# A change to a kernel

A Trainium2 kernel in Tile. Each change is traced through the code before it is run; then its result is given, and at the end why.

## The inputs

From the reference program:

~~~python
D_MODEL = 1024
BATCH = 1
SEQ = 2048
DEPTH = 1
DEC_BATCH = 1
DEC_SEQ = 512
PAST_LEN = 128
D_MIX = D_MODEL
D_RWKV = D_MIX // 2
D_ATTN = D_MIX - D_RWKV
RWKV_HEAD = 64
N_RWKV_HEADS = D_RWKV // RWKV_HEAD
ATTN_HEAD = 64
N_ATTN_HEADS = D_ATTN // ATTN_HEAD
DECAY_LORA = 64
ICLR_LORA = 64
RWKV_COLS = 4 * D_RWKV + DECAY_LORA + ICLR_LORA
ATTN_COLS = 4 * D_ATTN
D_IN = RWKV_COLS + ATTN_COLS
N_DIR = 2
GRID_W = 64
NA_ROWS = 8
NA_COLS = 16
RMS_EPS = 1e-6
LNX_EPS = 64e-5
kernel_name = 'hybrid_rwkv7_natten2d_encoder'
_first_inputs = setup_inputs
_narrow_inputs = setup_inputs
~~~

The reference program's inputs, by name, type and shape:

~~~text
x_prompt: float32 [1, 2048, 1024]
x_sample: float32 [1, 512, 1024]
norm_g: float32 [1, 1024]
w_in: float32 [1, 1024, 4224]
shift_mu: float32 [1, 2176]
w0: float32 [1, 2, 512]
w_up: float32 [1, 2, 64, 512]
a0: float32 [1, 2, 512]
a_up: float32 [1, 2, 64, 512]
k_k: float32 [1, 512]
k_a: float32 [1, 512]
r_k: float32 [1, 8, 64]
lnx_g: float32 [1, 512]
lnx_b: float32 [1, 512]
q_norm_g: float32 [1, 64]
k_norm_g: float32 [1, 64]
rpb: float32 [1, 8, 15, 31]
w_out: float32 [1, 1024, 1024]
~~~

## The kernel

This version passes the check below. Parts that the changes do not touch are left out, as marked.

~~~python
import numpy as np
import concourse.bass as bass
import concourse.bass_isa as bass_isa
import concourse.tile as tile
from concourse import mybir
F32 = mybir.dt.float32
F32R = mybir.dt.float32r
F16 = mybir.dt.float16
I32 = mybir.dt.int32
AF = mybir.ActivationFunctionType
ALU = mybir.AluOpType
AX = mybir.AxisListType
PSUM = bass.MemoryType.PSUM
DRAM = bass.MemoryType.DRAM
NTOK = 2560
NTILE = 20
HALF_C = 0.5 * float(np.exp(-0.5))
LN_2_14 = float(14.0 * np.log(2.0))
NEG = -1.0e30
IN_NAMES = [
    "x", "wr", "wa", "wo", "ng", "mu", "up", "w0", "a0", "kk", "ka", "rk", "lg", "lb", "gq", "gk",
    "b_top", "b_mid", "b_bot", "b_smp", "ident", "mask", "sgn", "smask", "blk",
]
def tile_order():
    t = np.arange(NTOK).reshape(5, 8, 4, 16).transpose(0, 2, 1, 3)
    return t.reshape(-1)
def score_masks():
    s = np.arange(64)[:, None]
    t = np.arange(64)[None, :]
    before = (s < t).astype(np.float32)
    upto = {0: (s <= t).astype(np.float32), 1: ((63 - s) >= t).astype(np.float32)}
    out = np.zeros((2, 128, 128), np.float32)
    for d in range(2):
        out[d, :64, :64] = before
        out[d, :64, 64:] = -upto[d]
        out[d, 64:, :64] = before
        out[d, 64:, 64:] = upto[d]
    return np.ascontiguousarray(out.transpose(1, 0, 2))
# ... lines 39 to 43 left out
    for name, (r0, k0, nr, rows) in kinds.items():
        per = []
        for ct in range(4):
# ... lines 47 to 60 left out
def layouts(inp):
# ... lines 62 to 66 left out
        for part in (1, 0, 2, 3):
# ... lines 68 to 73 left out
    res = {
# ... lines 75 to 81 left out
        "gq": np.tile(a["q_norm_g"][0], 2)[:, None], "gk": np.tile(a["k_norm_g"][0], 2)[:, None],
# ... lines 83 to 85 left out
        "smask": np.tile(np.concatenate([np.zeros(1), np.ones(64)]).astype(np.float32), (128, 8)),
# ... lines 87 to 91 left out
    def __init__(self, buf, steps, arr, dt):
        self.buf, self.steps, self.arr, self.dt = buf, steps, arr, dt
    @property
    def shape(self):
        return self.arr.shape
    def __getitem__(self, idx):
        return Ref(self.buf, self.steps + (lambda a: a[idx],), self.arr[idx], self.dt)
    def first_partition(self):
        return (self.arr.ctypes.data - self.buf.arr.ctypes.data) // self.buf.arr.strides[0]
    def rearrange(self, pat, **sizes):
        return Ref(self.buf, self.steps + (lambda a: a.rearrange(pat, **sizes),), view_rearrange(self.arr, pat, sizes),
                   self.dt)
    def to_broadcast(self, shape):
        shape = list(shape)
        return Ref(self.buf, self.steps + (lambda a: a.to_broadcast(shape),), np.broadcast_to(self.arr, shape), self.dt)
    def bitcast(self, dt):
        return Ref(self.buf, self.steps + (lambda a: a.bitcast(dt),), self.arr, dt)
    def real(self):
        a = self.buf.real()[:]
        for f in self.steps:
            a = f(a)
        return a
# ... lines 114 to 141 left out
    def __init__(self, make, shape, dt, psum, prior):
        super().__init__(self, (), np.empty(shape, np.dtype("V%d" % mybir.dt.size(dt))), dt)
        self.make, self.psum, self.prior, self.tile = make, psum, prior, None
        self.wrote, self.read, self.before, self.closed = [], [], [], False
    def real(self):
        if self.tile is None:
            self.tile = self.make()
        return self.tile
class Plan:
    ENGINES = ("tensor", "vector", "scalar", "gpsimd", "sync")
    NOTICE = {"tensor": {"tensor": 0.0, "vector": 0.2, "scalar": 0.2, "gpsimd": 0.2, "sync": 0.19},
# ... lines 153 to 156 left out
    def __init__(self, tc):
        self.tc, self.ops, self.boost = tc, [], 0
    def pool(self, bufs=1, **kw):
        return PlanPool(self, self.tc.alloc_tile_pool(bufs=bufs, **kw), kw.get("space") == PSUM, bufs)
    def engine(self, name):
        return PlanEngine(self, name)
    def add(self, eng, call, args, kw):
        out = kw["out"] if "out" in kw else args[0]
        writes = [a for a in (out, kw.get("accum_out")) if isinstance(a, Ref)]
# ... lines 166 to 194 left out
    def cost(eng, call, out, reads, kw):
# ... lines 196 to 214 left out
        return (0.068 + n * (0.00104 if two or psum else 0.00052) + (0.061 if n > 1 else 0) * pointers)
    def run(self):
        import heapq
        ops = self.ops
# ... lines 219 to 229 left out
        dma = 0.0
        def release(op):
            t = max([0.0] + [q.end + self.NOTICE[q.eng][op.eng] for q in op.deps if q.end is not None])
            heapq.heappush(future[op.eng], (t, op.prio, op.n, op))
# ... lines 234 to 238 left out
        while left:
# ... lines 240 to 248 left out
            if best is None:
                raise RuntimeError("the plan's buffers wait for each other")
            start, e = best
            queue = ready[e]
# ... lines 253 to 278 left out
class ArrayClock:
    WINDOW = 4096 / 1200.0
    def __init__(self):
        self.fast, self.window, self.work = False, 0, {}
    def advance(self, start):
        w = int(start / self.WINDOW)
        while self.window < w:
            busy = self.work.pop(self.window, 0.0) / self.WINDOW
            self.fast = busy >= (0.41 if self.fast else 0.77)
            self.window += 1
    def wants_full(self, start):
        self.advance(start)
        if not self.fast:
            return True
        left = (self.window + 1) * self.WINDOW - start
        return self.work.get(self.window, 0.0) + 0.45 * left < 0.43 * self.WINDOW
    def run(self, start, op):
        self.advance(start)
        if op.args[0].first_partition():
            return 0.055
        cost, rows = op.cost * (1 if self.fast else 2), op.args[1].shape[0]
        x, end = start, start + cost
        while x < end:
            w = int(x / self.WINDOW + 1e-9)
            y = min(end, (w + 1) * self.WINDOW)
            self.work[w] = self.work.get(w, 0.0) + (y - x) * rows / 128.0
            x = y if y > x else end
        return cost
def same(a, b):
    return a.shape == b.shape and a.strides == b.strides and a.ctypes.data == b.ctypes.data
def overlap(a, b):
    try:
        return np.shares_memory(a, b, max_work=300)
    except np.exceptions.TooHardError:
        return True
class Op:
    __slots__ = ("gid", "n", "eng", "call", "args", "kw", "cost", "prio", "deps", "users", "left", "start", "end",
                 "done")
    def __init__(self, n, eng, call, args, kw, cost, prio):
        self.n, self.eng, self.call, self.args, self.kw, self.cost, self.prio = n, eng, call, args, kw, cost, prio
        self.deps, self.users, self.left, self.end, self.done = set(), [], 0, None, False
    def full(self):
        return self.args[1].shape[0] == 128 and not self.args[0].first_partition()
    def bytes(self):
        return next(a.arr.nbytes for a in self.args if isinstance(a, Ref))
    def issue(self, nc):
        real = lambda a: a.real() if isinstance(a, Ref) else a
        getattr(getattr(nc, self.eng), self.call)(*[real(a) for a in self.args],
                                                  **{k: real(v) for k, v in self.kw.items()})
class PlanEngine:
    def __init__(self, plan, name):
        self.plan, self.name = plan, name
    def __getattr__(self, call):
        return lambda *args, **kw: self.plan.add(self.name, call, args, kw)
class PlanPool:
    def __init__(self, plan, pool, psum, bufs):
        self.plan, self.pool, self.psum, self.bufs, self.turns = plan, pool, psum, bufs, {}
    def tile(self, shape, dt, name, tag=None, bufs=None):
        tag, bufs = tag or name, bufs or self.bufs
        turn = self.turns.setdefault(tag, [])
        b = Buf(lambda: self.pool.tile(shape, dt, tag=tag, name=name, bufs=bufs), shape, dt, self.psum,
                turn[-bufs] if len(turn) >= bufs else None)
        turn.append(b)
        return b
    def release(self):
        self.pool.release()
def encoder_layer(tc, x, wr, wa, wo, ng, mu, up, w0, a0, kk, ka, rk, lg, lb, gq, gk,
                  b_top, b_mid, b_bot, b_smp, ident, mask, sgn, smask, blk, y):
    plan = Plan(tc)
    T, V, S, G, D = (plan.engine(e) for e in Plan.ENGINES)
    biases = [b_top, b_mid, b_mid, b_bot, b_smp]
    cst = plan.pool(name="cst", bufs=1)
    dr = plan.pool(name="dr", bufs=1, space=DRAM)
    ps = plan.pool(name="ps", bufs=2, space=PSUM)
    def bank(tag, n=512):
        return ps.tile([128, n], F32, tag=tag, name=tag)
    def const(src, shape, name):
        t = cst.tile(shape, F32, name=name)
        D.dma_start(t, src)
        return t
    idt = const(ident, [128, 128], "idt")
    ngt = const(ng, [128, 8], "ngt")
    mut = const(mu, [128, 17], "mut")
    ang = cst.tile([128, 8], F32, name="ang")
    V.scalar_tensor_tensor(out=ang, in0=ngt, scalar=-1.0, in1=ngt, op0=ALU.mult, op1=ALU.max)
    hmu = cst.tile([128, 17], F32, name="hmu")
    omu = cst.tile([128, 17], F32, name="omu")
    V.tensor_scalar(out=hmu, in0=mut, scalar1=0.5, scalar2=None, op0=ALU.mult)
    V.tensor_scalar(out=omu, in0=mut, scalar1=-1.0, scalar2=1.0, op0=ALU.mult, op1=ALU.add)
    def dram(shape, name, dt=F32):
        return dr.tile(shape, dt, name=name)
    zl = [dram([128, 512], f"zl{b}") for b in range(5)]
    zrk = [[dram([2, 128, 512], f"zrk{p}_{b}") for b in range(5)] for p in range(4)]
    zvg = [[dram([2, 128, 512], f"zvg{p}_{b}") for b in range(5)] for p in range(4)]
    vtok = [[dram([2, 512, 128], f"vtok{p}_{b}") for b in range(5)] for p in range(4)]
    ssd = [[dram([2, 8, 2, 64], f"ssd{p}_{b}") for b in range(5)] for p in range(4)]
    qtd = [[dram([128, 512], f"qtd{b}_{p}") for p in range(4)] for b in range(5)]
    vad = dram([NTOK, 512], "vad")
    sgd = [dram([4, 128, 512], f"sgd{b}") for b in range(5)]
    xd = [dram([2, 128, 8, 512], f"xd{b}", F16) for b in range(5)]
    mixd = [[dram([128, 128], f"mix{i}_{k}") for k in range(8)] for i in range(NTILE)]
    def rsqrt(pool, v, n, tag):
        r = pool.tile([128, n], F32, tag="rsr" + tag, name="rsq_r")
        t = pool.tile([128, n], F32, tag="rst" + tag, name="rsq_t")
        V.tensor_scalar(out=r[:].bitcast(I32), in0=v[:].bitcast(I32), scalar1=1, scalar2=-1,
                        op0=ALU.logical_shift_right, op1=ALU.bitwise_xor)
        V.tensor_scalar(out=r[:].bitcast(I32), in0=r[:].bitcast(I32), scalar1=0x5F3759E0, scalar2=None, op0=ALU.add)
        for _ in range(4):
            V.tensor_tensor(out=t, in0=r, in1=r, op=ALU.mult)
            V.tensor_tensor(out=t, in0=t, in1=v, op=ALU.mult)
            V.tensor_scalar(out=t, in0=t, scalar1=-0.5, scalar2=1.5, op0=ALU.mult, op1=ALU.add)
            V.tensor_tensor(out=r, in0=r, in1=t, op=ALU.mult)
        return r
    def natural(ap):
        return ap.rearrange("p (r t c) -> p t r c", t=4, c=16)
    def tiled(ap):
        return ap.rearrange("p (t r c) -> p t r c", t=4, c=16)
    def wprep(pool, src, n, tag, stage=2, keep=2):
        w = pool.tile([128, 8, n], F32, tag=tag + "w", name="w_" + tag, bufs=stage)
        D.dma_start(w, src)
        am = pool.tile([128, 8], F32, tag=tag + "am", name="am")
        V.tensor_reduce(out=am, in_=w, op=ALU.max, axis=AX.X, apply_absolute_value=True)
        V.tensor_tensor(out=am, in0=am, in1=ang, op=ALU.mult)
        m1 = pool.tile([128, 4], F32, tag=tag + "m", name="m1", bufs=keep + 1)
        V.tensor_reduce(out=m1[:, 0:1], in_=am, op=ALU.max, axis=AX.X)
        G.partition_all_reduce(m1[:, 1:2], m1[:, 0:1], 128, bass_isa.ReduceOp.max)
        V.tensor_scalar(out=m1[:, 1:2], in0=m1[:, 1:2], scalar1=1e-20, scalar2=None, op0=ALU.max)
        V.reciprocal(m1[:, 2:3], m1[:, 1:2])
        gs = pool.tile([128, 8], F32, tag=tag + "gs", name="gs")
        V.tensor_scalar(out=gs, in0=ngt, scalar1=m1[:, 2:3], scalar2=2.0 ** 14, op0=ALU.mult, op1=ALU.mult)
        V.tensor_scalar(out=m1[:, 3:4], in0=m1[:, 1:2], scalar1=2.0 ** -24, scalar2=None, op0=ALU.mult)
        V.tensor_tensor(out=w, in0=w, in1=gs[:, :, None].to_broadcast([128, 8, n]), op=ALU.mult)
        hi = pool.tile([128, 8, n], F16, tag=tag + "h", name="hi_" + tag, bufs=keep)
        lo = pool.tile([128, 8, n], F16, tag=tag + "l", name="lo_" + tag, bufs=keep)
        S.copy(out=hi, in_=w)
        G.tensor_tensor(out=lo, in0=w, in1=hi, op=ALU.subtract)
        return hi, lo, m1
    xpool = plan.pool(name="xpool", bufs=1)
    xh = [xpool.tile([128, 8, 512], F16, name=f"xh{b}") for b in range(5)]
    xl = [xpool.tile([128, 8, 512], F16, name=f"xl{b}") for b in range(5)]
    apool = plan.pool(name="apool", bufs=1)
    kT = apool.tile([128, 4, NTOK], F32, name="kT")
    vsc = apool.tile([128, 2], F32, name="vsc")
    p1 = plan.pool(name="p1", bufs=2)
    if True:
        gqt = p1.tile([128, 1], F32, name="gqt", bufs=1)
        gkt = p1.tile([128, 1], F32, name="gkt", bufs=1)
        D.dma_start(gqt, gq)
        D.dma_start(gkt, gk)
        gq8 = p1.tile([128, 1], F32, name="gq8", bufs=1)
        V.tensor_scalar(out=gq8, in0=gqt, scalar1=0.125, scalar2=None, op0=ALU.mult)
        for b in range(5):
            xt = [None] * 4
            ss = p1.tile([128, 4], F32, tag="ss", name="ss")
            for j in range(4):
                xt[j] = p1.tile([128, 1024], F32, tag="xt", name="xt", bufs=4)
                D.dma_start(xt[j], x[4 * b + j])
                jk = p1.tile([128, 1024], F32, tag="jk", name="jk", bufs=1)
                S.activation(out=jk, in_=xt[j], func=AF.Square, accum_out=ss[:, j:j + 1])
            V.tensor_scalar(out=ss, in0=ss, scalar1=1.0 / 1024, scalar2=1e-6, op0=ALU.mult, op1=ALU.add)
            rs = rsqrt(p1, ss, 4, "x")
            V.tensor_scalar(out=rs, in0=rs, scalar1=1024.0, scalar2=None, op0=ALU.mult)
            for j in range(4):
                V.tensor_scalar(out=xt[j], in0=xt[j], scalar1=rs[:, j:j + 1], scalar2=None, op0=ALU.mult)
            for k in range(8):
                pt = bank("tr")
                for j in range(4):
                    T.transpose(pt[:, j * 128:(j + 1) * 128], xt[j][:, k * 128:(k + 1) * 128], idt)
                S.copy(out=xh[b][:, k], in_=pt)
                V.tensor_tensor(out=xl[b][:, k], in0=pt, in1=xh[b][:, k], op=ALU.subtract)
            D.dma_start(xd[b][0], xh[b])
            D.dma_start(xd[b][1], xl[b])
        for gi, kind, e in [(g, kd, e) for g, kd in ((1, "k"), (2, "v"), (0, "q"), (3, "g")) for e in range(2)]:
            hi, lo, m1 = wprep(p1, wa[gi, e], 256, "wa")
            if kind == "v":
                V.tensor_scalar(out=vsc[:, e:e + 1], in0=m1[:, 1:2], scalar1=2.0 ** -6, scalar2=None, op0=ALU.mult)
            if kind == "g":
                hs = p1.tile([128, 1], F32, tag="hs", name="hs")
                V.tensor_scalar(out=hs, in0=m1[:, 3:4], scalar1=0.5, scalar2=None, op0=ALU.mult)
            ec = slice(256 * e, 256 * e + 256)
            for b in range(5):
                if kind in "kq":
                    z = p1.tile([128, 4, 256], F32, tag="z", name="z", bufs=2)
                    ss = p1.tile([128, 16], F32, tag="ssq", name="ssq")
                for j in range(4):
                    pa = bank("acc", n=256)
                    n = 0
                    for wt, xx in ((lo, xh), (hi, xl), (hi, xh)):
                        for k in range(8):
                            T.matmul(pa, xx[b][:, k, j * 128:(j + 1) * 128], wt[:, k], start=n == 0, stop=n == 23)
                            n += 1
                    if kind in "kq":
                        S.activation(out=z[:, j], in_=pa, func=AF.Copy, scale=m1[:, 3:4])
                        sq = p1.tile([128, 256], F32, tag="sq", name="sq")
                        G.tensor_tensor(out=sq, in0=z[:, j], in1=z[:, j], op=ALU.mult)
                        V.tensor_reduce(out=ss[:, j * 4:j * 4 + 4], in_=sq[:].rearrange("p (h d) -> p h d", d=64),
                                        op=ALU.add, axis=AX.X)
                    elif kind == "v":
                        vt = p1.tile([128, 256], F32, tag="gz", name="vt", bufs=3)
                        S.activation(out=vt, in_=pa, func=AF.Copy, scale=2.0 ** -19)
                        dst = vad[b * 512:(b + 1) * 512, ec].rearrange("(r t c) e -> t r c e", t=4, c=16)
                        D.dma_start(dst[j], vt)
                    else:
                        gz = p1.tile([128, 256], F32, tag="gz", name="gz", bufs=3)
                        th = p1.tile([128, 256], F32, tag="sq", name="gth")
                        S.activation(out=gz, in_=pa, func=AF.Copy, scale=m1[:, 3:4])
                        S.activation(out=th, in_=pa, func=AF.Tanh, scale=hs)
                        V.scalar_tensor_tensor(out=gz, in0=th, scalar=1.0, in1=gz, op0=ALU.add, op1=ALU.mult)
                        D.dma_start(sgd[b][j][:, ec], gz)
                if kind in "kq":
                    V.tensor_scalar(out=ss, in0=ss, scalar1=1.0 / 64, scalar2=1e-6, op0=ALU.mult, op1=ALU.add)
                    rs = rsqrt(p1, ss, 16, "n")
                    zv = z[:].rearrange("p j (h d) -> p (j h) d", d=64)
                    V.tensor_tensor(out=zv, in0=zv, in1=rs[:, :, None].to_broadcast([128, 16, 64]), op=ALU.mult)
                    for p in range(2):
                        pt = bank("tr")
                        for j in range(4):
                            T.transpose(pt[:, j * 128:(j + 1) * 128], z[:, j, p * 128:(p + 1) * 128], idt)
                        if kind == "q":
                            qt = p1.tile([128, 512], F32, tag="qt", name="qt")
                            S.activation(out=qt, in_=pt, func=AF.Copy, scale=gq8)
                            D.dma_start(qtd[b][2 * e + p], qt)
                        else:
                            S.activation(out=natural(kT[:, 2 * e + p, b * 512:(b + 1) * 512]), in_=tiled(pt[:]),
                                         func=AF.Copy, scale=gkt)
    print("phase 1", plan.run())
    p1.release()
    kkt = cst.tile([128, 4], F32, name="kkt")
    D.dma_start(kkt, kk)
    bkt = cst.tile([128, 128], F32, name="bkt")
    D.dma_start(bkt, blk)
    pool_keep = [5]
    def rwkv_weights(pool, gi):
        hi, lo, m1 = wprep(pool, wr[gi], 128, "wr", 1, pool_keep[0])
        return {"gi": gi, "p": (gi - 1) // 4, "part": "krvg"[(gi - 1) % 4] if gi else "l", "hi": hi, "lo": lo, "m1": m1}
    def rwkv_block(pool, take, W, b, xhb, xlb):
        pa = take()
        n = 0
        for wt, xx in (("lo", xhb), ("hi", xlb), ("hi", xhb)):
            for k in range(8):
                T.matmul(pa, W[wt][:, k], xx[:, k], start=n == 0, stop=n == 23)
                n += 1
        ub = pool.tile([128, 514], F32, tag="ub", name="ub", bufs=6)
        S.activation(out=natural(ub[:, 1:513]), in_=tiled(pa[:]), func=AF.Copy, scale=W["m1"][:, 3:4])
        last = W.pop("last", None)
        if last is None:
            G.memset(ub[:, 0:1], 0.0)
        else:
            G.tensor_copy(ub[:, 0:1], last[:, 512:513])
            G.tensor_copy(last[:, 513:514], ub[:, 1:2])
            shifted(pool, take, W, b - 1, last)
        if b < 3:
            W["last"] = ub
        else:
            G.memset(ub[:, 513:514], 0.0)
            shifted(pool, take, W, b, ub)
    def shifted(pool, take, W, b, ub):
        gi, p, part = W["gi"], W["p"], W["part"]
        temp = lambda shape, name: pool.tile(shape, F32, tag="sm", name=name, bufs=4)
        sm = temp([128, 512], "sm")
        G.tensor_tensor(out=sm, in0=ub[:, 0:512], in1=ub[:, 2:514], op=ALU.add)
        z = temp([128, 512], "zz")
        S.activation(out=z, in_=ub[:, 1:513], func=AF.Copy, scale=omu[:, gi:gi + 1])
        V.scalar_tensor_tensor(out=z, in0=sm, scalar=hmu[:, gi:gi + 1], in1=z, op0=ALU.mult, op1=ALU.add)
        if part == "l":
            S.activation(out=z[0:64], in_=z[0:64], func=AF.Tanh)
            D.dma_start(zl[b], z)
        elif part == "k":
# ... lines 547 to 551 left out
            s2 = pool.tile([2, 2, 512], F32, tag="ssq2", name="s2", bufs=1)
            for d in range(2):
                dst = s2[:, d].rearrange("p (c s) -> p c s", s=64)
                V.tensor_copy(dst[:, :, ::-1] if d else dst, pq[0:2].rearrange("p (c s) -> p c s", s=64))
                D.dma_start(ssd[p][b][d].rearrange("c h t -> h c t"), dst)
        elif part == "r":
            D.dma_start(zrk[p][b][0], z)
        elif part == "v":
            D.dma_start(zvg[p][b][0], z)
            for d in range(2):
# ... lines 562 to 567 left out
                for j in range(4):
                    T.transpose(pt[:, j * 128:(j + 1) * 128], z[:, j * 128:(j + 1) * 128], idt)
                vt = temp([128, 4, 128], "vt2")
                S.copy(out=vt[:].rearrange("p j d -> p (j d)"), in_=pt)
                D.dma_start(vtok[p][b][d].rearrange("(j s) d -> s j d", s=128), vt)
        else:
            th = temp([128, 512], "gth2")
            S.activation(out=th, in_=z, func=AF.Tanh, scale=0.5)
            V.scalar_tensor_tensor(out=z, in0=th, scalar=1.0, in1=z, op0=ALU.add, op1=ALU.mult)
            D.dma_start(zvg[p][b][1], z)
    p2 = plan.pool(name="p2", bufs=2)
    p3 = plan.pool(name="p3", bufs=2)
    def attention():
        for ct in range(4):
            w0c = (0, 8, 24, 32)[ct]
            vb = {}
            def vblock(g):
                if g not in vb:
                    st = p3.tile([128, 512], F32, tag="vst", name="vst", bufs=1)
                    src = vad[g * 256:(g + 1) * 256].rearrange("(r c) e -> r c e", c=64)
                    D.dma_start(st, src[:, w0c:w0c + 32])
                    h = p3.tile([128, 512], F16, tag="vh", name="vh", bufs=5)
                    l = p3.tile([128, 512], F16, tag="vl", name="vl", bufs=5)
                    S.copy(out=h, in_=st)
                    G.tensor_tensor(out=l, in0=st, in1=h, op=ALU.subtract)
                    vb[g] = (h, l)
                return vb[g]
            for rb in range(5):
                g0, ng_ = ((0, 3), (1, 4), (3, 4), (5, 3), (8, 2))[rb]
                nk = ng_ * 128
                blocks = [vblock(g0 + i) for i in range(ng_)]
                qt = p3.tile([128, 4, 128], F32, tag="qt", name="aqt")
                for p in range(4):
                    D.dma_start(qt[:, p], qtd[rb][p][:, ct * 128:(ct + 1) * 128])
                sg = p3.tile([128, 512], F32, tag="sg", name="asg", bufs=1)
                D.dma_start(sg, sgd[rb][ct])
                po = bank("o")
                sums = p3.tile([128, 8], F32, tag="sums", name="sums")
                for h in range(8):
                    l0, hp = (h % 2) * 64, h // 2
                    sc = bank("sc")
                    keys = kT[l0:l0 + 64, hp, g0 * 256:(g0 + ng_) * 256].rearrange("p (r c) -> p r c", c=64)
                    T.matmul(sc[:, 0:nk], qt[l0:l0 + 64, hp], keys[:, :, w0c:w0c + 32], start=True, stop=True)
                    bt = p3.tile([128, 512], F32, tag="bt", name="bt", bufs=3)
                    D.dma_start(bt[:, 0:nk], biases[rb][ct, h])
                    m = p3.tile([128, 2], F32, tag="m", name="m", bufs=4)
                    V.tensor_tensor_reduce(out=bt[:, 0:nk], in0=sc[:, 0:nk], in1=bt[:, 0:nk], scale=1.0, scalar=-3e38,
                                           op0=ALU.add, op1=ALU.max, accum_out=m[:, 0:1])
                    V.tensor_scalar(out=m[:, 1:2], in0=m[:, 0:1], scalar1=-1.0, scalar2=LN_2_14,
                                    op0=ALU.mult, op1=ALU.add)
                    pe = p3.tile([128, 512], F32, tag="pe", name="pe")
                    S.activation(out=pe[:, 0:nk], in_=bt[:, 0:nk], func=AF.Exp, bias=m[:, 1:2],
                                 accum_out=sums[:, h:h + 1])
                    pt = bank("tr")
                    for i in range(ng_):
                        T.transpose(pt[:, i * 128:(i + 1) * 128], pe[:, i * 128:(i + 1) * 128], idt)
                    ph = p3.tile([128, 512], F16, tag="ph", name="ph")
                    pl = p3.tile([128, 512], F16, tag="pl", name="pl")
                    S.copy(out=ph[:, 0:nk], in_=pt[:, 0:nk])
                    V.tensor_tensor(out=pl[:, 0:nk], in0=pt[:, 0:nk], in1=ph[:, 0:nk], op=ALU.subtract)
                    n = 0
                    for i in range(ng_):
                        vh, vl = blocks[i]
                        cs = slice(i * 128, (i + 1) * 128)
                        for pp, vv in ((pl, vh), (ph, vl), (ph, vh)):
                            T.matmul(po[:, h * 64:(h + 1) * 64], pp[:, cs], vv[:, h * 64:(h + 1) * 64],
                                     start=n == 0, stop=n == 3 * ng_ - 1)
                            n += 1
                V.reciprocal(sums, sums)
                for e in range(2):
                    V.tensor_scalar(out=sums[:, 4 * e:4 * e + 4], in0=sums[:, 4 * e:4 * e + 4], scalar1=vsc[:, e:e + 1],
                                    scalar2=None, op0=ALU.mult)
                o = p3.tile([128, 512], F32, tag="o", name="ao")
                V.tensor_tensor(out=o[:].rearrange("p (h d) -> p h d", d=64),
                                in0=po[:].rearrange("p (h d) -> p h d", d=64),
                                in1=sums[:, :, None].to_broadcast([128, 8, 64]), op=ALU.mult)
                G.tensor_tensor(out=o, in0=o, in1=sg, op=ALU.mult)
                pt = bank("tr")
                for i in range(4):
                    T.transpose(pt[:, i * 128:(i + 1) * 128], o[:, i * 128:(i + 1) * 128], idt)
                mx = p3.tile([128, 4, 128], F32, tag="o", name="amx")
                S.copy(out=mx[:].rearrange("p i q -> p (i q)"), in_=pt)
                for i in range(4):
                    D.dma_start(mixd[4 * rb + ct][4 + i], mx[:, i])
    attention()
    Ws = [rwkv_weights(p2, gi) for gi in range(5)]
    for b in (4, 0, 1, 2, 3):
        for W in Ws:
            rwkv_block(p2, lambda: bank("acc"), W, b, xh[b], xl[b])
    print("phase 2", plan.run())
    p3.release()
    p2.release()
    apool.release()
    xpool.release()
    ps.release()
    ps3 = plan.pool(name="ps3", bufs=2, space=PSUM)
    c3 = plan.pool(name="c3", bufs=1)
    NJ, NAK, RK, NY = 4, 1, 2, 3
    p4 = plan.pool(name="p4", bufs=2)
    def bank3(tag="acc"):
        return ps3.tile([128, 512], F32, tag=tag, name="b_" + tag, bufs={"z": 2, "u": 2, "acc": 2, "inv": 1, "in": 1}[tag])
    def const3(src, shape, name):
        t = c3.tile(shape, F32, name=name)
        D.dma_start(t, src)
        return t
    w0t = const3(w0, [128, 8], "w0t")
# ... lines 674 to 682 left out
        V.tensor_scalar(out=t, in0=t, scalar1=0.5, scalar2=None, op0=ALU.mult)
    oka = c3.tile([128, 4], F32, name="oka")
    V.tensor_scalar(out=oka, in0=kat, scalar1=-1.0, scalar2=1.0, op0=ALU.mult, op1=ALU.add)
    rkb = c3.tile([128, 4, 128], F32, name="rkb")
    for p in range(4):
        V.tensor_scalar(out=rkb[:, p], in0=bkt, scalar1=rkt[:, p:p + 1], scalar2=None, op0=ALU.mult)
    s2s = []
    for i in range(2):
        t = c3.tile([128, 8, 65], F32, name=f"s2_{i}")
        G.memset(t[:, :, 0:1], 0.0)
        s2s.append(t)
    sts = [[], []]
    for d in range(2):
        for i in range(3):
            t = c3.tile([128, 128], F32, name=f"st{d}_{i}")
            G.memset(t, 0.0)
            sts[d].append(t)
    turn = [0, 0]
    bd = [[dram([2, 128, 512], f"bd{p}_{b}") for b in range(5)] for p in range(4)]
    yd = [[dram([128, 512], f"yd{p}_{b}") for b in range(5)] for p in range(4)]
    steps = []
    for p in range(4):
        steps.append((p, (4, 4)))
        for i in range(4):
            steps.append((p, (i, 3 - i)))
    cnt = [0]
    ydone, state = set(), {}
    chunks = lambda ap: ap.rearrange("p (c s) -> p c s", s=64)
    def prep(p, d, b):
        J = {"p": p, "d": d, "b": b, "first": b in ((0, 4), (3, 4))[d]}
        rt = p4.tile([128, 8, 64], F32, tag="rt", name="rt", bufs=RK)
        kt = p4.tile([128, 8, 64], F32, tag="kt", name="kt", bufs=RK)
        upt = p4.tile([128, 128], F32, tag="upt", name="upt")
        D.dma_start(upt, up[:, d, p * 128:(p + 1) * 128])
        lw = p4.tile([128, 512], F32, tag="lw", name="lw", bufs=1)
# ... lines 718 to 720 left out
        i = 4 * d + p
        pw = bank3()
        T.matmul(pw, upt[0:64], lw[0:64], start=True, stop=True)
        s2 = s2s[cnt[0] % 2]
        cnt[0] += 1
        S.activation(out=s2[:, :, 1:65], in_=chunks(pw[:]), func=AF.Tanh, scale=0.5, bias=w0t[:, i:i + 1])
        pb = bank3()
        T.matmul(pb, upt[64:128], lw[64:128], start=True, stop=True)
        tha = p4.tile([128, 8, 64], F32, tag="tha", name="tha", bufs=1)
        S.activation(out=tha, in_=chunks(pb[:]), func=AF.Tanh, scale=0.5, bias=a0t[:, i:i + 1])
        V.tensor_scalar(out=s2[:, :, 1:65], in0=s2[:, :, 1:65], scalar1=1.0, scalar2=None, op0=ALU.add)
        Em = p4.tile([128, 8, 65], F32, tag="Em", name="Em", bufs=1)
        flat = Em[:].rearrange("p c s -> p (c s)")
        V.tensor_tensor_scan(flat, smt, s2[:].rearrange("p c s -> p (c s)"), 0.0, ALU.mult, ALU.add)
        E = p4.tile([128, 8, 65], F32, tag="E", name="E", bufs=1)
        S.activation(out=E[:].rearrange("p c s -> p (c s)"), in_=flat, func=AF.Exp, scale=HALF_C)
        S.activation(out=flat, in_=flat, func=AF.Exp, scale=-HALF_C)
        J["g"] = gt = p4.tile([128, 8], F32, tag="gt", name="gt", bufs=6)
        G.tensor_copy(gt, Em[:, :, 64])
        J["QR"] = QR = p4.tile([128, 8, 2, 64], F32, tag="QR", name="QR", bufs=NJ)
        AK = p4.tile([128, 8, 2, 64], F32, tag="AK", name="AK", bufs=NAK)
        K = AK[:, :, 1, ::-1] if d else AK[:, :, 1]
        S.activation(out=QR[:, :, 0], in_=kt[:, :, ::-1] if d else kt, func=AF.Copy, scale=kkt[:, p:p + 1])
        V.scalar_tensor_tensor(out=AK[:, :, 0], in0=tha[:, :, ::-1] if d else tha, scalar=1.0, in1=QR[:, :, 0],
                               op0=ALU.add, op1=ALU.mult)
        S.activation(out=tha, in_=tha, func=AF.Identity, scale=kat[:, p:p + 1], bias=oka[:, p:p + 1])
# ... lines 747 to 758 left out
        J["SC"] = SC = p4.tile([128, 8, 2, 128], F32, tag="SC", name="SC", bufs=NJ)
        both = lambda ap: ap.rearrange("p a s -> p (a s)")
# ... lines 761 to 769 left out
        J["AT"] = AT = p4.tile([128, 8, 128], F32, tag="AT", name="AT", bufs=NJ)
# ... lines 771 to 776 left out
    def inverse(jobs):
        p = jobs[0]["p"]
        ad = dr.tile([64, 1024], F32, tag="ad", name="ad", bufs=2)
        units = lambda ap: ap.rearrange("p c h t -> p (c h) t")
# ... lines 781 to 785 left out
        mt = p4.tile([64, 32, 32], F32, tag="mt", name="mt", bufs=1)
        D.dma_start(mt[:].rearrange("p s t -> p (s t)"), ad)
        rs = p4.tile([64, 32], F32, tag="rs", name="rs")
        for d, J in enumerate(jobs):
            D.dma_start(rs[32 * d:32 * d + 32], ssd[p][J["b"]][d].rearrange("c h (k t) -> (c h k) t", t=32))
        V.tensor_scalar(out=rs, in0=rs, scalar1=1e-24, scalar2=2.0, op0=ALU.max, op1=ALU.mult)
        V.reciprocal(rs, rs)
        nrs = p4.tile([64, 32], F32, tag="nrs", name="nrs")
        V.tensor_scalar(out=nrs, in0=rs, scalar1=-1.0, scalar2=None, op0=ALU.mult)
        X = p4.tile([64, 32, 32], F32, tag="X", name="X", bufs=1)
        tmp = p4.tile([64, 256], F32, tag="tmp", name="tmp", bufs=1)
# ... lines 797 to 807 left out
        td = dr.tile([2, 64, 1024], F32, tag="td", name="td", bufs=2)
        D.dma_start(td[0], X[:].rearrange("p s t -> p (s t)"))
        D.dma_start(td[1], mt[:].rearrange("p s t -> p (s t)"))
        for d, J in enumerate(jobs):
            SC = J["SC"]
            SU = units(SC[:])
# ... lines 814 to 817 left out
            t11 = p4.tile([32, 16, 32], F32, tag="t11", name="t11", bufs=1)
            D.dma_start(t11, t_[0])
            bs = p4.tile([64, 16, 32], F32, tag="bs", name="bs", bufs=1)
# ... lines 821 to 828 left out
            J["UV"] = UV = p4.tile([128, 8, 128], F32, tag="UV", name="UV", bufs=4)
            D.dma_start(UV[64:128], vtok[p][J["b"]][d].rearrange("(c s) d -> s c d", s=64))
    def next_state(d):
        turn[d] = (turn[d] + 1) % 3
        return sts[d][turn[d]]
    def chain_chunk(J, c, yt):
# ... lines 835 to 851 left out
        zs = p4.tile([64, 128], F32, tag=f"zs{d}", name="zs")
        S.copy(out=zs, in_=pz[0:64, 0:128])
        for h in range(2):
            l0 = 64 * h
            T.matmul(pu[0:64, l0:l0 + 64], SC[0:64, c, h, 0:64], zs[:, l0:l0 + 64], start=True, stop=True)
        S.copy(out=UV[0:64, c], in_=pu[0:64, 0:128])
        for h in range(2):
            l0 = 64 * h
            T.matmul(pu[l0:l0 + 64, 128:192], AT[:, c, l0:l0 + 64], UV[:, c, l0:l0 + 64], start=True, stop=True)
        S1 = next_state(d)
        scale = not (d == 1 and last_of_job)
        for l, q in halves:
            src = pu[l, 128:192]
            if S0 is None:
                if scale:
                    V.tensor_scalar(out=S1[l, q], in0=src, scalar1=gt[l, gcol:gcol + 1], scalar2=None, op0=ALU.mult)
                else:
                    V.tensor_copy(S1[l, q], src)
            elif scale:
                junk = p4.tile([128, 1], F32, tag="junk", name="junk", bufs=4)
                V.tensor_tensor_reduce(out=S1[l, q], in0=src, in1=S0[l, q], scale=gt[l, gcol:gcol + 1], scalar=0.0,
                                       op0=ALU.add, op1=ALU.max, accum_out=junk[l])
            else:
                V.tensor_tensor(out=S1[l, q], in0=src, in1=S0[l, q], op=ALU.add)
        state[d] = S1
        for h in range(2):
# ... lines 878 to 880 left out
        r0, y0 = 64 * (c % 2), (c // 2) * 128
        S.copy(out=yt[r0:r0 + 64, y0:y0 + 128], in_=pz[64:128, 0:128])
    def finish_job(J, t):
        p, b = J["p"], J["b"]
        if (p, b) not in ydone:
            ydone.add((p, b))
            D.dma_start(yd[p][b], t)
            return
        y1 = p4.tile([128, 512], F32, tag="fy", name="fy", bufs=1)
        D.dma_start(y1, yd[p][b])
        G.tensor_tensor(out=t, in0=t, in1=y1, op=ALU.add)
        t3 = t[:].rearrange("p (g e) -> p g e", e=64)
        mean = p4.tile([128, 8], F32, tag="mean", name="mean")
        V.tensor_reduce(out=mean, in_=t3, op=ALU.add, axis=AX.X)
        V.tensor_scalar(out=mean, in0=mean, scalar1=1.0 / 64, scalar2=None, op0=ALU.mult)
        G.tensor_tensor(out=t3, in0=t3, in1=mean[:, :, None].to_broadcast([128, 8, 64]), op=ALU.subtract)
        sq = y1
        S.activation(out=sq, in_=t, func=AF.Square)
        var = p4.tile([128, 8], F32, tag="var", name="var")
        V.tensor_reduce(out=var, in_=sq[:].rearrange("p (g e) -> p g e", e=64), op=ALU.add, axis=AX.X)
        V.tensor_scalar(out=var, in0=var, scalar1=1.0 / 64, scalar2=64e-5, op0=ALU.mult, op1=ALU.add)
        rs = rsqrt(p4, var, 8, "f")
        G.tensor_tensor(out=t3, in0=t3, in1=rs[:, :, None].to_broadcast([128, 8, 64]), op=ALU.mult)
        vt = p4.tile([128, 512], F32, tag="fv", name="fv", bufs=1)
        gt = p4.tile([128, 512], F32, tag="fg", name="fg", bufs=1)
        D.dma_start(vt, zvg[p][b][0])
        D.dma_start(gt, zvg[p][b][1])
        pb = bank3("inv")
        rd = p4.tile([128, 2, 512], F32, tag="rd", name="rd", bufs=1)
        D.dma_start(rd, bd[p][b].rearrange("d p s -> p d s"))
        V.tensor_tensor(out=rd[:, 0], in0=rd[:, 0], in1=rd[:, 1], op=ALU.add)
        T.matmul(pb, rkb[:, p], rd[:, 0], start=True, stop=True)
        V.tensor_tensor(out=vt, in0=pb, in1=vt, op=ALU.mult)
        pt = bank3("inv")
        for j in range(4):
            T.transpose(pt[:, j * 128:(j + 1) * 128], t[:, j * 128:(j + 1) * 128], idt)
        yn = sq
        S.activation(out=yn, in_=pt, func=AF.Identity, scale=lgt[:, p:p + 1], bias=lbt[:, p:p + 1])
        G.tensor_tensor(out=yn, in0=yn, in1=vt, op=ALU.add)
        G.tensor_tensor(out=tiled(vt[:]), in0=natural(yn[:]), in1=natural(gt[:]), op=ALU.mult)
        for j in range(4):
            D.dma_start(mixd[4 * b + j][p], vt[:, j * 128:(j + 1) * 128])
    N = len(steps)
    J = {}
    def do_prep(n):
        if n < N:
            p, bs = steps[n]
            J[n] = [prep(p, d, bs[d]) for d in range(2)]
    def do_inverse(n):
        if n < N:
            inverse(J[n])
    pool_keep[0] = 4
    feeds = [(p, b) for p in range(1, 4) for b in (4, 0, 1, 2, 3)]
    Wp = {}
    def feed(n):
        if n >= len(feeds):
            return
        p, b = feeds[n]
        if p not in Wp:
            Wp[p] = [rwkv_weights(p4, 1 + 4 * p + j) for j in range(4)]
        xx = p4.tile([128, 2, 8, 512], F16, tag="xx", name="xx", bufs=1)
        D.dma_start(xx[:, 0], xd[b][0])
        D.dma_start(xx[:, 1], xd[b][1])
        for W in Wp[p]:
            rwkv_block(p4, lambda: bank3("in"), W, b, xx[:, 0], xx[:, 1])
    do_prep(0)
    do_inverse(0)
    feed(0)
    do_prep(1)
    for n in range(N):
        plan.boost = 3000
        ys = [p4.tile([128, 512], F32, tag="yt", name="yt", bufs=NY) for _ in range(2)]
        for c in range(8):
            chain_chunk(J[n][0], c, ys[0])
            chain_chunk(J[n][1], 7 - c, ys[1])
        plan.boost = 0
        for d in range(2):
            finish_job(J[n][d], ys[d])
        do_inverse(n + 1)
        do_prep(n + 2)
        feed(n + 1)
    print("phase 3", plan.run())
    p4.release()
    c3.release()
    ps3.release()
    ps5 = plan.pool(name="ps5", bufs=4, space=PSUM)
    p5 = plan.pool(name="p5", bufs=2)
    woh = p5.tile([128, 8, 1024], F32R, name="woh", bufs=1)
    wol = p5.tile([128, 8, 1024], F32R, name="wol", bufs=1)
    for k in range(8):
        w = p5.tile([128, 1024], F32, tag="wst", name="wst", bufs=3)
        D.dma_start(w, wo[:, k])
        S.copy(out=woh[:, k], in_=w)
        V.tensor_tensor(out=wol[:, k], in0=w, in1=woh[:, k].bitcast(F32), op=ALU.subtract)
    for i in range(NTILE):
        xt = p5.tile([128, 1024], F32, tag="xr", name="xr", bufs=3)
        D.dma_start(xt, x[i])
        m = p5.tile([128, 8, 128], F32, tag="mm", name="mm", bufs=3)
        for k in range(8):
            D.dma_start(m[:, k], mixd[i][k])
        mh = p5.tile([128, 8, 128], F32R, tag="mh", name="mh")
        ml = p5.tile([128, 8, 128], F32R, tag="ml", name="ml")
        S.copy(out=mh, in_=m)
        V.tensor_tensor(out=ml, in0=m, in1=mh[:].bitcast(F32), op=ALU.subtract)
        for n in range(2):
            pa = ps5.tile([128, 512], F32, tag="out", name="out")
            q = 0
            for a_, w_ in ((ml, woh), (mh, wol), (mh, woh)):
                for k in range(8):
                    T.matmul(pa, a_[:, k], w_[:, k, n * 512:(n + 1) * 512], start=q == 0, stop=q == 23)
                    q += 1
            V.tensor_tensor(out=xt[:, n * 512:(n + 1) * 512], in0=pa, in1=xt[:, n * 512:(n + 1) * 512], op=ALU.add)
        D.dma_start(y[i], xt)
    print("phase 4", plan.run())
    p5.release()
    ps5.release()
    for pool in (dr, cst):
        pool.release()
def kernel(**inputs):
    import concourse.bacc as bacc
    from concourse.bass_utils import run_bass_kernel_spmd
    host = layouts(inputs)
    nc = bacc.Bacc("TRN2", target_bir_lowering=False, num_devices=1)
    arrays, args = {}, []
    for name in IN_NAMES:
        arrays[f"in_{name}_dram"] = host[name]
        args.append(nc.dram_tensor(f"in_{name}_dram", host[name].shape, mybir.dt.from_np(host[name].dtype),
                                   kind="ExternalInput").ap())
    args.append(nc.dram_tensor("out_0_dram", (NTILE, 128, 1024), F32, kind="ExternalOutput").ap())
    with tile.TileContext(nc) as tc:
        encoder_layer(tc, *args)
    r = run_bass_kernel_spmd(nc, [arrays], core_ids=[0])
    got = np.asarray(r.results[0]["out_0_dram"]).reshape(NTOK, 1024)
    out = np.empty_like(got)
    out[tile_order()] = got
    return out[None, :2048], out[None, 2048:]
~~~

## The check

Each version is built for the chip and then run in the instruction-level simulator with its race detector on. The run must end, and the outputs must be finite and agree with the reference within bounds. A version can fail by a data race, a semaphore race, a deadlock, NaN or inf, wrong values, a read of memory that it has not written, or a refusal by the build. The simulator fills memory that was never written with NaN and refuses most reads of bytes that still belong to an earlier tile. Tile gives a tile its slot at its first write; tiles of one tag take their slots in the order in which the code first writes them, while other ready work may be reordered; a deadlock over slots is found when the kernel is built. The race detector takes semaphore waits and drains, with what follows from them, as order. Queue order serves between TensorE's matmuls and transposes, except in the row-tile case below; on another engine it does not order a compute instruction's write after an earlier compute instruction's read, whatever the distance. It also counts as data races, when nothing orders them, two engines on one PSUM bank and 32-partition quadrant, reads included; two matmuls from different row tiles of one tiling mode into one bank and quadrant; and two Pool instructions in which different Q7 cores both read or both write the same 16 partitions, the cores being counted from each operand's start partition. A wait on an engine's compute instruction covers its earlier compute instructions. Most reads of SBUF or PSUM bytes last written under another tensor's name are refused, padding included.

## Change 1, to the kernel above

~~~diff
--- before.py
+++ after.py
@@ -376,7 +376,8 @@
     vad = dram([NTOK, 512], "vad")
     sgd = [dram([4, 128, 512], f"sgd{b}") for b in range(5)]
     xd = [dram([2, 128, 8, 512], f"xd{b}", F16) for b in range(5)]
-    mixd = [[dram([128, 128], f"mix{i}_{k}") for k in range(8)] for i in range(NTILE)]
+    mixd = [dram([4, 128, 8, 128], f"mix{b}") for b in range(5)]
+    part = [dram([128, 1024], f"part{i}") for i in range(16)]
     def rsqrt(pool, v, n, tag):
         r = pool.tile([128, n], F32, tag="rsr" + tag, name="rsq_r")
         t = pool.tile([128, n], F32, tag="rst" + tag, name="rsq_t")
@@ -516,7 +517,7 @@
         n = 0
         for wt, xx in (("lo", xhb), ("hi", xlb), ("hi", xhb)):
             for k in range(8):
-                T.matmul(pa, W[wt][:, k], xx[:, k], start=n == 0, stop=n == 23)
+                T.matmul(pa, W[wt][:, k], xx[k], start=n == 0, stop=n == 23)
                 n += 1
         ub = pool.tile([128, 514], F32, tag="ub", name="ub", bufs=6)
         S.activation(out=natural(ub[:, 1:513]), in_=tiled(pa[:]), func=AF.Copy, scale=W["m1"][:, 3:4])
@@ -647,13 +648,13 @@
                     T.transpose(pt[:, i * 128:(i + 1) * 128], o[:, i * 128:(i + 1) * 128], idt)
                 mx = p3.tile([128, 4, 128], F32, tag="o", name="amx")
                 S.copy(out=mx[:].rearrange("p i q -> p (i q)"), in_=pt)
-                for i in range(4):
-                    D.dma_start(mixd[4 * rb + ct][4 + i], mx[:, i])
+                D.dma_start(mixd[rb][ct][:, 4:8], mx)
     attention()
     Ws = [rwkv_weights(p2, gi) for gi in range(5)]
     for b in (4, 0, 1, 2, 3):
         for W in Ws:
-            rwkv_block(p2, lambda: bank("acc"), W, b, xh[b], xl[b])
+            rwkv_block(p2, lambda: bank("acc"), W, b, [xh[b][:, k] for k in range(8)],
+                       [xl[b][:, k] for k in range(8)])
     print("phase 2", plan.run())
     p3.release()
     p2.release()
@@ -918,8 +919,7 @@
         S.activation(out=yn, in_=pt, func=AF.Identity, scale=lgt[:, p:p + 1], bias=lbt[:, p:p + 1])
         G.tensor_tensor(out=yn, in0=yn, in1=vt, op=ALU.add)
         G.tensor_tensor(out=tiled(vt[:]), in0=natural(yn[:]), in1=natural(gt[:]), op=ALU.mult)
-        for j in range(4):
-            D.dma_start(mixd[4 * b + j][p], vt[:, j * 128:(j + 1) * 128])
+        D.dma_start(mixd[b][:, :, p].rearrange("j c t -> c j t"), vt[:].rearrange("c (j t) -> c j t", t=128))
     N = len(steps)
     J = {}
     def do_prep(n):
@@ -938,11 +938,63 @@
         p, b = feeds[n]
         if p not in Wp:
             Wp[p] = [rwkv_weights(p4, 1 + 4 * p + j) for j in range(4)]
-        xx = p4.tile([128, 2, 8, 512], F16, tag="xx", name="xx", bufs=1)
-        D.dma_start(xx[:, 0], xd[b][0])
-        D.dma_start(xx[:, 1], xd[b][1])
+        xx = []
+        for i in range(2):
+            for k in (0, 4):
+                t = p4.tile([128, 4, 512], F16, tag="xx", name="xx", bufs=4)
+                D.dma_start(t, xd[b][i][:, k:k + 4])
+                xx.append(t)
         for W in Wp[p]:
-            rwkv_block(p4, lambda: bank3("in"), W, b, xx[:, 0], xx[:, 1])
+            rwkv_block(p4, lambda: bank3("in"), W, b, [xx[k // 4][:, k % 4] for k in range(8)],
+                       [xx[2 + k // 4][:, k % 4] for k in range(8)])
+    def out_weights(ks, e):
+        slots = [("wrh", 4)] * 4 + [("wrl", 4)] * 4 + [("ub", 6)] * 6
+        ws = {}
+        for k in ks:
+            w = p4.tile([128, 512], F32, tag="sm", name="wst", bufs=4)
+            D.dma_start(w, wo[:, k, e * 512:(e + 1) * 512])
+            if k == 3 and len(ks) > 1:
+                both = p4.tile([128, 2, 512], F32R, tag="wrw", name="wo3", bufs=1)
+                hi, lo = both[:, 0], both[:, 1]
+            else:
+                hi, lo = (p4.tile([128, 512], F32R, tag=t, name="wo_" + t, bufs=n)[:]
+                          for t, n in (slots.pop(0), slots.pop(0)))
+            S.copy(out=hi, in_=w)
+            V.tensor_tensor(out=lo, in0=w, in1=hi.bitcast(F32), op=ALU.subtract)
+            ws[k] = (hi, lo)
+        return ws
+    def out_tile(i, ks, ws, src, dst):
+        k0, k1 = min(ks), max(ks) + 1
+        m, mh, ml = (p4.tile([128, 8, 128], t, tag="xx", name=nm, bufs=4)[:, k0:k1]
+                     for t, nm in ((F32, "mm"), (F32R, "mh"), (F32R, "ml")))
+        D.dma_start(m, mixd[i // 4][i % 4][:, k0:k1])
+        S.copy(out=mh, in_=m)
+        V.tensor_tensor(out=ml, in0=m, in1=mh.bitcast(F32), op=ALU.subtract)
+        for e, w in ws.items():
+            ec = slice(e * 512, e * 512 + 512)
+            xt = p4.tile([128, 512], F32, tag="sm", name="xr", bufs=4)
+            D.dma_start(xt, src[:, ec])
+            pa = bank3("in")
+            n = 0
+            for a_, w_ in ((ml, 0), (mh, 1), (mh, 0)):
+                for k in ks:
+                    T.matmul(pa, a_[:, k - k0], w[k][w_], start=n == 0, stop=n == 3 * len(ks) - 1)
+                    n += 1
+            V.tensor_tensor(out=xt, in0=pa, in1=xt, op=ALU.add)
+            D.dma_start(dst[:, ec], xt)
+    units = [(e, i) for e in range(2) for i in ([*range(16), 16, 17, 18, 19] if e == 0 else [16, 17, 18, 19, *range(16)])]
+    ow = {}
+    def out_ahead(count):
+        for _ in range(count):
+            if not units:
+                return
+            e, i = units.pop(0)
+            if e not in ow:
+                ow[e] = out_weights([0, 1, 2, 4, 5, 6, 7, 3], e)
+            if i < 16:
+                out_tile(i, [0, 1, 2, 4, 5, 6, 7], {e: ow[e]}, x[i], part[i])
+            else:
+                out_tile(i, list(range(8)), {e: ow[e]}, x[i], y[i])
     do_prep(0)
     do_inverse(0)
     feed(0)
@@ -959,41 +1011,17 @@
         do_inverse(n + 1)
         do_prep(n + 2)
         feed(n + 1)
+        if n >= 14:
+            out_ahead(7)
+    out_ahead(len(units))
+    last = {0: out_weights([3], 0), 1: ow[1]}
+    for b in (1, 2, 0, 3):
+        for i in range(4 * b, 4 * b + 4):
+            out_tile(i, [3], last, part[i], y[i])
     print("phase 3", plan.run())
     p4.release()
     c3.release()
     ps3.release()
-    ps5 = plan.pool(name="ps5", bufs=4, space=PSUM)
-    p5 = plan.pool(name="p5", bufs=2)
-    woh = p5.tile([128, 8, 1024], F32R, name="woh", bufs=1)
-    wol = p5.tile([128, 8, 1024], F32R, name="wol", bufs=1)
-    for k in range(8):
-        w = p5.tile([128, 1024], F32, tag="wst", name="wst", bufs=3)
-        D.dma_start(w, wo[:, k])
-        S.copy(out=woh[:, k], in_=w)
-        V.tensor_tensor(out=wol[:, k], in0=w, in1=woh[:, k].bitcast(F32), op=ALU.subtract)
-    for i in range(NTILE):
-        xt = p5.tile([128, 1024], F32, tag="xr", name="xr", bufs=3)
-        D.dma_start(xt, x[i])
-        m = p5.tile([128, 8, 128], F32, tag="mm", name="mm", bufs=3)
-        for k in range(8):
-            D.dma_start(m[:, k], mixd[i][k])
-        mh = p5.tile([128, 8, 128], F32R, tag="mh", name="mh")
-        ml = p5.tile([128, 8, 128], F32R, tag="ml", name="ml")
-        S.copy(out=mh, in_=m)
-        V.tensor_tensor(out=ml, in0=m, in1=mh[:].bitcast(F32), op=ALU.subtract)
-        for n in range(2):
-            pa = ps5.tile([128, 512], F32, tag="out", name="out")
-            q = 0
-            for a_, w_ in ((ml, woh), (mh, wol), (mh, woh)):
-                for k in range(8):
-                    T.matmul(pa, a_[:, k], w_[:, k, n * 512:(n + 1) * 512], start=q == 0, stop=q == 23)
-                    q += 1
-            V.tensor_tensor(out=xt[:, n * 512:(n + 1) * 512], in0=pa, in1=xt[:, n * 512:(n + 1) * 512], op=ALU.add)
-        D.dma_start(y[i], xt)
-    print("phase 4", plan.run())
-    p5.release()
-    ps5.release()
     for pool in (dr, cst):
         pool.release()
 def kernel(**inputs):
~~~

### Trace

1. Hunks, in order.
   - `mixd`: 160 DRAM tiles become five of [4,128,8,128]. `part` is new: 16 DRAM tiles of [128,1024].
   - `rwkv_block`: the moving operand is `xx[k]`, an item of a list.
   - Attention: one DMA of `mx` [128,4,128] into `mixd[rb][ct][:, 4:8]`. The phase 2 caller passes lists of slices.
   - `finish_job`: one DMA of `vt` into `mixd[b][:, :, p]`, rearranged to c j t.
   - `feed`: four "xx" tiles [128,4,512] F16, bufs=4, replace one large tile.
   - New `out_weights` (tags sm, wrh, wrl, ub, wrw), `out_tile` (tags xx, sm, PSUM tag in), `units` and `out_ahead`.
   - Loop: `out_ahead(7)` for n >= 14, the remainder, then a pass with ks=[3]. Phase 4 and its pools go.

2. `rwkv_block` and `feed`. `xx[k // 4][:, k % 4]` for k=0, 3, 4, 7 gives tile 0 columns 0 and 3, then tile 1 columns 0 and 3. The low half uses `xx[2 + k // 4]`. Loads are `xd[b][i][:, k:k + 4]` with k in (0, 4), appended in the order hi0, hi4, lo0, lo4. The indices agree, and each matmul operand is still [128,512] F16. Phase 2 uses `xh[b][:, k]`, the same bytes as before.

3. Sizes by tag. An old xx tile was 2·8·512·2 = 16384 B per partition; now there are four of 4·512·2 = 4096 B, again 16384 B. The mm, mh and ml tiles are 8·128·4 = 4096 B. wrh and wrl were 8·128·2 = 2048 B, equal to 512·4. ub was 514·4 = 2056 B and now also holds 2048 B tiles. wrw was 8·128·4 = 4096 B, equal to 2·512·4. SBUF does not grow from these tags.

4. Does `out_weights` run out of slots? The order is 0, 1, 2, 4, 5, 6, 7, 3. k=0 and 1 take four wrh, k=2 and 4 take four wrl, and k=5, 6, 7 take six ub. That is 14 pops of 14 entries. k=3 takes `both` in wrw. The counts match bufs 4, 4, 6 and 1.

5. Could those slots still be needed by `feed`? `feeds` has 15 entries; the loop's last is `feed(14)` at n=13, with p=3, b=3. There `shifted(pool, take, W, b, ub)` consumes the final ub and no `W["last"]` remains. `out_ahead` starts at n=14, later in code order, so nothing written after it needs an rwkv weight. The e=1 set is created only after all twenty e=0 units. `out_weights([3], 0)` pops two wrh slots, displacing e=1's k=0 pair, whose last use is in the e=1 units before it. `ow[1][3]` sits in wrw and is not displaced. No slot cycle appears here.

6. xx as used by `out_tile`: three tiles per call in four slots. Counted by the plan's turns (`turn[-bufs]`), first call: mm 0, mh 1, ml 2; next: mm 3, mh 0, ml 1. Each displaced tile is finished by an earlier call's copy, subtract and matmuls, or, for `feed`'s tiles, by the matmuls of `rwkv_block`, none of which needs a later tile. PSUM tag "in" has one buffer, evacuated by the VectorE add, so it also moves on. The bodies of `add` and `run` are partly left out, so their exact handling of `prior` is not judged.

7. Operands: `S.copy(out=hi, in_=w)` writes F32R, `hi.bitcast(F32)` exists on Ref, and the matmul takes [128,128] and [128,512] into a [128,512] F32 bank. That is 2 KiB, the one-bank limit the Trainium skill states under PSUM. With ks=[3], `a_[:, k - k0]` is column 0 of an [..., 3:4] slice, which is consistent. GpSimd receives no PSUM operand.

8. When is each column of `mixd` written? Columns 4 to 7 come in phase 2. Column p comes at the second `finish_job` of (p, b). Steps for p=2 are n=10 (4,4), 11 (0,3), 12 (1,2), 13 (2,1), 14 (3,0). So b=1 and b=2 finish at n=13, and b=0 and b=3 at n=14, before `out_ahead(7)`. For p=3 the steps are n=15 to 19: b=4 finishes at n=15, b=1 and 2 at n=18, b=0 and 3 at n=19.

9. Run `out_ahead`. n=14 does e=0, i=0..6; n=15 i=7..13; n=16 i=14..19 and e=1, i=16. n=17 does 17, 18, 19, 0..3; n=18 4..10; n=19 11..15. Tiles 16 to 19 need k=3 of b=4, present since n=15. The 40 units are exhausted within 42 turns.

10. Question: does a tile with i < 16 leave k=3 untouched? The matmul loop `for k in ks` skips it. The load, however, uses `k0, k1 = min(ks), max(ks) + 1`. For [0, 1, 2, 4, 5, 6, 7] that is 0 and 8, so `D.dma_start(m, mixd[i // 4][i % 4][:, k0:k1])` reads all eight columns. At n=14, i=0 this includes `mixd[0][0][:, 3]`, 128·128 fp32 that only `finish_job` for p=3, b=0 writes, at n=19.

11. Could reordering put that write first? The write follows the read in code order on the same bytes, so a dependency makes the write come after the read. The final [3] pass exists because column 3 arrives late. No memset or DMA fills it earlier; the only two writers of `mixd` are the ones in step 8. The bytes are therefore never-written DRAM, filled with NaN.

12. What happens next: `S.copy(out=mh, in_=m)` and the subtract carry NaN through column 3 of mh and ml. The matmuls do not read it, so `part` and `y` would remain finite. The NaN stays on the way, but the read itself is of memory that was not written, which the check names as a failure.

13. Remaining places. `part[i]` gets both 512-column halves from e=0 and e=1 before the last pass reads it. `y[0..15]` is written there, and `y[16..19]` in the units. In the last pass, order (1, 2, 0, 3) reads column 3 after n=18 and n=19. All of these close.

14. Weighing: slot reuse, shapes and output coverage hold on the printed lines. The load of columns 0:8 at n=14 reads unwritten `mixd` bytes on every schedule, and is repeated for all sixteen tiles of e=0. The forecast is a refused read of never-written memory; the alternative label would be the NaN it carries into mh.

Verdict before the run: it reads memory that it has not written, or goes out of bounds (chance of passing: 12 in 100).

### Result

The version produced NaN or inf.

~~~text
NonfiniteError: mix0_6648 has 16384 nan elements, 12.5%
~~~

## Trying a fix

Step 10 found it: `mix0_6648` is `mixd[0]`, and the load `[:, k0:k1]` takes 128·8·128 = 131072 elements. The 16384 NaN elements are its column 3, 128·128, exactly 12.5%. The load, copy and subtract must all leave that column out.

~~~diff
--- before.py
+++ after.py
@@ -965,8 +965,10 @@
         return ws
     def out_tile(i, ks, ws, src, dst):
-        k0, k1 = min(ks), max(ks) + 1
-        m, mh, ml = (p4.tile([128, 8, 128], t, tag="xx", name=nm, bufs=4)[:, k0:k1]
+        m, mh, ml = (p4.tile([128, 8, 128], t, tag="xx", name=nm, bufs=4)[:, 0:len(ks)]
                      for t, nm in ((F32, "mm"), (F32R, "mh"), (F32R, "ml")))
-        D.dma_start(m, mixd[i // 4][i % 4][:, k0:k1])
+        for k0, k1 in ((0, 3), (3, 4), (4, 8)):
+            if k0 in ks:
+                j = ks.index(k0)
+                D.dma_start(m[:, j:j + k1 - k0], mixd[i // 4][i % 4][:, k0:k1])
         S.copy(out=mh, in_=m)
         V.tensor_tensor(out=ml, in0=m, in1=mh.bitcast(F32), op=ALU.subtract)
@@ -979,5 +981,5 @@
             for a_, w_ in ((ml, 0), (mh, 1), (mh, 0)):
                 for k in ks:
-                    T.matmul(pa, a_[:, k - k0], w[k][w_], start=n == 0, stop=n == 3 * len(ks) - 1)
+                    T.matmul(pa, a_[:, ks.index(k)], w[k][w_], start=n == 0, stop=n == 3 * len(ks) - 1)
                     n += 1
             V.tensor_tensor(out=xt, in0=pa, in1=xt, op=ALU.add)
~~~

With seven columns, `m` is packed from 0:3 and 4:8, so column 3 is neither loaded nor converted, and `ks.index(k)` picks the matching operand. Eight columns stay in order and the last pass uses slot 0. Tile sizes and slot counts stay the same; a full load becomes three DMAs. The first run may have hidden a fault in the plan's slot order or in the F32R reuse of old tags, but steps 4 to 9 count in favour of a pass. Chance of passing: 85 in 100.

The patched version passed the check.

The run confirms that loading and converting the columns in `ks` alone clears the NaN report, and that the packed operands give right values; nothing was run on a chip. It is a cure that keeps the early units. It gives up the single load per tile: two DMAs for seven columns, three for eight, all of which the copy and the subtract depend on. The same lines mend the e=1 tiles 0 to 3, loaded at n=17. The hunks were not tested singly.

## Why change 1 failed

The rule comes from the check and the message: memory that was never written holds NaN, and a NaN in the source of a load is reported whether or not a matmul uses it. The columns that a load spans have to be written by then, not just those that the loop names.

By the code a chip is unharmed: the stale column reaches `m`, `mh` and `ml`, but no matmul reads it, so only the checker objects. In the kernel before the change, phase 4 was issued after `print("phase 3", plan.run())`, with every `mixd` tile already written.

The trace in hindsight. Step 10 decided it, with step 8's write times and step 9's unit schedule; both recount correctly. Step 14 forecast "a refused read of never-written memory", but the message reports NaN elements in the source of the load. Step 12 had the NaN reaching `mh` and `ml`; the report names the DRAM source, so whether the copies ran is not shown. Step 6 left the bodies of `add` and `run` unjudged; the patched version keeps those slot tags and passed, so they bring no fault there.

To carry over. When a loop skips an index in a list but the load spans from its minimum to its maximum, check who has written the skipped slice by the time of the load, since the simulator counts it even if no matmul uses it.
